# A change to a kernel

A Trainium2 kernel in Tile for eight cores. Each change is traced through the code before it is run; then its result is given, and at the end why.

## The inputs

From the reference program:

~~~python
D_MODEL = 1024
BATCH = 1
SEQ = 256
DEPTH = 1
MEM_LEN = 256
DA_HEADS = 4
DA_QK_DIM = 64
DA_V_DIM = 2 * DA_QK_DIM
DA_QK_WIDTH = DA_HEADS * 2 * DA_QK_DIM
DA_WIDTH = DA_HEADS * DA_V_DIM
Q_BLOCK = 128
HG_HEADS = 4
HG_K = 128
HG_V = 128
HG_WIDTH = HG_HEADS * HG_K
HG_CHUNK = 64
CA_HEADS = 4
CA_DIM = 128
CA_WIDTH = CA_HEADS * CA_DIM
N_BRANCH = 3
IN_WIDTHS = (DA_QK_WIDTH, DA_QK_WIDTH, DA_WIDTH,
             HG_WIDTH, HG_WIDTH, HG_HEADS * HG_V, HG_HEADS * HG_V,
             CA_WIDTH, N_BRANCH * D_MODEL)
IN_TOTAL = sum(IN_WIDTHS)
N_EXPERTS = 16
N_GROUPS = 4
EXPERTS_PER_GROUP = N_EXPERTS // N_GROUPS
TOP_K = 2
D_EXPERT = 512
EPS = 1e-6
kernel_name = "hybrid_diffattn_hgrn2_memxattn_groupmoe"
_drawn_inputs = setup_float32
def setup_float32(seed: int = 0) -> dict:
    key = jax.random.key(0)
    ks = jax.random.split(key, 20)
    f32 = jnp.float32
    D = D_MODEL
    n = lambda k, shape, s: jax.random.normal(k, shape, f32) * s
    return {
        "x": n(ks[0], (BATCH, SEQ, D), 1.0),
        "mem": n(ks[1], (BATCH, MEM_LEN, D), 1.0),
        "g_mix": 1.0 + n(ks[2], (DEPTH, D), 0.02),
        "w_in": n(ks[3], (DEPTH, D, IN_TOTAL), D ** -0.5),
        "da_lambda": n(ks[4], (DEPTH, 4, DA_QK_DIM), 0.1),
        "da_sub_g": 1.0 + n(ks[5], (DEPTH, DA_V_DIM), 0.02),
        "hg_lower_bounds": n(ks[6], (DEPTH, HG_WIDTH), 0.1),
        "hg_out_g": 1.0 + n(ks[7], (DEPTH, HG_V), 0.02),
        "g_mem": 1.0 + n(ks[8], (DEPTH, D), 0.02),
        "w_mem_kv": n(ks[9], (DEPTH, D, 2 * CA_WIDTH), D ** -0.5),
        "w_branch": n(ks[10], (DEPTH, N_BRANCH, DA_WIDTH, D), DA_WIDTH ** -0.5),
        "w_out": n(ks[11], (DEPTH, D, D), 0.5 * D ** -0.5),
        "g_ffn": 1.0 + n(ks[12], (DEPTH, D), 0.02),
        "w_router": n(ks[13], (D, N_EXPERTS), D ** -0.5),
        "router_bias": n(ks[14], (N_EXPERTS,), 0.01),
        "w_exp_gate": n(ks[15], (DEPTH, N_EXPERTS, D, D_EXPERT), D ** -0.5),
        "w_exp_up": n(ks[16], (DEPTH, N_EXPERTS, D, D_EXPERT), D ** -0.5),
        "w_exp_down": n(ks[17], (DEPTH, N_EXPERTS, D_EXPERT, D), 0.5 * D_EXPERT ** -0.5),
        "g_final": 1.0 + n(ks[18], (D,), 0.02),
    }
def setup_float32(seed=0):
    import zlib
    import numpy as np
    out = dict(_drawn_inputs(seed))
    spreads = {}
    factors = {'da_lambda': 58.724,
     'hg_out_g': 20.341,
     'g_mem': 8.0,
     'g_final': 8.447,
     'da_sub_g': 5.471,
     'g_ffn': 3.359}
    for name, (base, spread) in spreads.items():
        noise = np.random.default_rng([zlib.crc32(name.encode()), seed]).standard_normal(out[name].shape)
        drawn = base * np.exp(spread * noise) if base else spread * noise
        out[name] = __import__('jax').numpy.asarray(drawn.astype(out[name].dtype))
    for name, factor in factors.items():
        out[name] = (out[name] * factor).astype(out[name].dtype)
    return out
def setup_inputs():
    return {k: jnp.asarray(v).astype(jnp.bfloat16) for k, v in setup_float32(0).items()}
~~~

## The kernel

This version passes the check below.

~~~python
import numpy as np
from contextlib import ExitStack
from concourse import mybir
import concourse.bass as bass
from concourse.masks import make_identity
BF = mybir.dt.bfloat16
F32 = mybir.dt.float32
U32 = mybir.dt.uint32
ALU = mybir.AluOpType
ACT = mybir.ActivationFunctionType
AX = mybir.AxisListType
GROUPS = [list(range(8))]
EPS = 1e-6
NEG = -1e30
BIG = 1e30
ALL = ("core_a", "core_b", "hbm")
CAP = 64
OFF = 1024
def input_shard_spec():
    return {
        "w_branch": (None, None, None, ALL),
        "w_out": (None, ALL, None),
        "w_exp_gate": (None, ALL, None, None),
        "w_exp_up": (None, ALL, None, None),
        "w_exp_down": (None, ALL, None, None),
    }
SHARE = {"xsrc": "shl8", "w_d0": "hhl8", "w_d1": "shl8", "zs": "xt", "dS": "st", "hs": "st", "gt": "hho8", "ysel": "hE", "xs": "hK", "x2g": "hth", "h2T": "hkk", "aT": "hlf", "x3": "hvv", "PT": "hD", "mgH": "q0"}
def _tables():
    i = np.arange(128)
    s, t = i[:, None], i[None, :]
    cols = [np.eye(128), np.ones((128, 128))]
    for half in (64, 32, 16, 8):
        node = 2 * half
        cols.append((s // node == t // node) & (s % node < half) & (t % node >= half))
    cols.append((s // 8 == t // 8) & (s <= t))
    row = lambda p: p // 64 * 16 + p % 16
    cols.append(row(s) == row(t))
    cols.append(row(s) == np.arange(32)[None, :])
    cols.append(s < t)
    cols.append(t // 16 % 4 == s)
    cols.append(np.broadcast_to(np.arange(CAP)[None, :] - OFF, (128, CAP)))
    shared = np.concatenate([c.astype(np.float32) for c in cols], axis=1)
    percore = np.zeros((8, 128, 517), np.float32)
    for c in range(8):
        h, role = c // 2, c % 2
        if role == 0:
            slope = 2.0 ** (-8.0 * (h + 1) / 4)
            for j in range(2):
                q, k = j * 128 + i[:, None], np.arange(256)[None, :]
                percore[c, :, j * 256:(j + 1) * 256] = np.where(q >= k, -slope * (q - k), NEG)
            percore[c, 0:64, 513] = 0.125
            percore[c, 64:128, 514] = 0.125
        else:
            percore[c, :, 513] = 128 ** -0.5
        percore[c, :, 512] = role
        percore[c, :, 515] = 1 - role
        percore[c, :, 516] = 0.8 * (1 - role)
    return shared, percore
def kernel(tc, ins, outs):
    nc = tc.nc
    out = outs[0]
    shared_np, percore_np = _tables()
    NS = shared_np.shape[1]
    shared_d = nc.inline_tensor(shared_np, name="tab_shared")
    percore_d = nc.inline_tensor(percore_np, name="tab_core")
    pid = nc.partition_id()
    head = pid // 2
    role = pid % 2
    with ExitStack() as ctx:
        cp = ctx.enter_context(tc.sbuf_pool(name="const", bufs=1))
        wp = ctx.enter_context(tc.sbuf_pool(name="wts", bufs=1))
        ap = ctx.enter_context(tc.sbuf_pool(name="act", bufs=1))
        pt = ctx.enter_context(tc.psum_pool(name="pt", bufs=2))
        pm = ctx.enter_context(tc.psum_pool(name="pm", bufs=3))
        pa = ctx.enter_context(tc.psum_pool(name="pa", bufs=3))
        def sb(shape, dt, name):
            return ap.tile(shape, dt, name=name, tag=SHARE.get(name, name))
        ld = nc.sync.dma_start
        x = ins["x"][0]
        mem = ins["mem"][0]
        w_in = ins["w_in"][0].rearrange("(k p) n -> p k n", p=128)
        w_kv = ins["w_mem_kv"][0].rearrange("(k p) n -> p k n", p=128)
        xt = sb([128, 2, 1024], BF, "xt")
        ld(out=xt[:, 0], in_=x[0:128, :])
        gcol = cp.tile([128, 2, 8], BF, name="gcol")
        nc.scalar.dma_start(out=gcol[:, 0, :], in_=ins["g_mix"][0].rearrange("(k p) -> p k", p=128))
        ld(out=xt[:, 1], in_=x[128:256, :])
        cs = cp.tile([128, NS], F32, name="cs")
        def wload(dst, src, off):
            return ld(out=dst, in_=src[:, :, bass.ds(off, 128)])
        def wtile(src, off, name):
            t = wp.tile([128, 8, 128], BF, name=name)
            if src is not None:
                wload(t[:], src, off)
            return t
        w_hf = wtile(w_in, 2048 + head * 128, "w_hf")
        w_hi = wtile(w_in, 2560 + head * 128, "w_hi")
        ld(out=cs[:, 0:256], in_=shared_d[:, 0:256])
        w_hq = wtile(w_in, 1536 + head * 128, "w_hq")
        w_hg = wtile(w_in, 3072 + head * 128, "w_hg")
        w_q = wtile(w_in, head * 128 + role * 3584, "w_q")
        st = sb([128, 2, 1024], BF, "st")
        w_k = wtile(None, 0, "w_k")
        w_v = wtile(None, 0, "w_v")
        for arm in tc.Switch({mybir.EngineType.SP: role}, 2):
            ld(out=st[:], in_=(mem if arm else x).rearrange("(t p) d -> p t d", p=128))
            ld(out=gcol[:, 1, :], in_=ins["g_mem" if arm else "g_mix"][0].rearrange("(k p) -> p k", p=128))
            wload(w_k[:], w_kv if arm else w_in, (0 if arm else 512) + head * 128)
            wload(w_v[:], w_kv if arm else w_in, (512 if arm else 1024) + head * 128)
        pc = cp.tile([128, 517], F32, name="pc")
        ld(out=pc[:], in_=percore_d[bass.ds(pid, 1)].rearrange("o p f -> p (o f)"))
        ld(out=cs[:, 256:], in_=shared_d[:, 256:])
        lamt = cp.tile([128, 4, 64], BF, name="lamt")
        ld(out=lamt[:], in_=ins["da_lambda"][0:1].to_broadcast([128, 4, 64]))
        gd = cp.tile([128, 2], BF, name="gd")
        ld(out=gd[:, 0:1], in_=ins["da_sub_g"][0].rearrange("(p o) -> p o", o=1))
        ld(out=gd[:, 1:2], in_=ins["hg_out_g"][0].rearrange("(p o) -> p o", o=1))
        BR = (1, 0, 2)
        w_gt = [wtile(w_in, 4096 + b * 1024 + pid * 128, f"w_gt{b}") for b in BR]
        w_br = wp.tile([128, 12, 128], BF, name="w_br")
        ld(out=w_br[:], in_=ins["w_branch"][0].rearrange("b (h p) n -> p (b h) n", p=128))
        w_o = wp.tile([128, 1024], BF, name="w_o")
        ld(out=w_o[:], in_=ins["w_out"][0])
        g4 = cp.tile([4, 2, 256], BF, name="g4")
        for j, gv in enumerate((ins["g_ffn"][0], ins["g_final"][:])):
            ld(out=g4[:, j, :], in_=gv.rearrange("(q f) -> q f", q=4))
        w_rt = wp.tile([128, 8, 16], BF, name="w_rt")
        ld(out=w_rt[:], in_=ins["w_router"].rearrange("(k p) e -> p k e", p=128))
        rb = cp.tile([32, 16], BF, name="rb")
        ld(out=rb[:], in_=ins["router_bias"][:].unsqueeze(0).to_broadcast([32, 16]))
        w_g = wp.tile([128, 2, 8, 512], BF, name="w_g")
        w_u = wp.tile([128, 2, 8, 512], BF, name="w_u")
        w_d = []
        chunks = []
        def after(i, j):
            tc.add_manual_dep(i.ins, j.ins.name, mybir.DependencyInfo(mybir.DependencyClass.Sync, mybir.DependencyReason.DATA), reason="pace")
        def wchunk(dst, src, dep=None):
            i = ld(out=dst, in_=src)
            if len(chunks) >= 2:
                after(i, chunks[-2])
            if dep is not None:
                after(i, dep)
            chunks.append(i)
        wsrc = []
        for e in range(2):
            for (wt, nm) in ((w_g, "w_exp_gate"), (w_u, "w_exp_up")):
                v = ins[nm][0, e].rearrange("(k p) n -> p k n", p=128)
                for q in range(2):
                    wsrc.append((wt[:, e, q * 4:q * 4 + 4], v[:, q * 4:q * 4 + 4]))
        def load_next(n, dep=None):
            for _ in range(n):
                if len(chunks) < 8:
                    wchunk(*wsrc[len(chunks)], dep)
                else:
                    e, q = (len(chunks) - 8) // 2, len(chunks) % 2
                    v = ins["w_exp_down"][0, e].rearrange("(k p) n -> p k n", p=128)
                    if q == 0:
                        w_d.append(sb([128, 4, 1024], BF, f"w_d{e}"))
                    wchunk(w_d[e][:, q * 2:q * 2 + 2], v[:, q * 2:q * 2 + 2], dep)
        load_next(6)
        o = 0
        def take(n):
            nonlocal o
            o += n
            return cs[:, o - n:o]
        ident = take(128)
        ones = take(128)
        masks = take(512)
        dmask = take(128)
        bsum = take(128)
        bsum32 = take(32)
        ltri = take(128)
        qsel = take(128)
        iota = take(CAP)
        halfc = pc[:, 512:513]
        yall = [sb([128, 8, 2, 128], BF, n) for n in ("yallH", "yallA0", "yallA1")]
        xrcv = sb([128, 8, 256], F32, "xrcv")
        hall = sb([128, 8, 256], BF, "hall")
        call = sb([128, 2, 16], F32, "call")
        zr = sb([128, 8, 256], BF, "zr")
        oall = [sb([128, 4, 256], BF, f"oall{t}") for t in range(2)]
        shared = [t[:] for t in yall] + [xrcv[:], hall[:], call[:], zr[:]] + [t[:] for t in oall]
        cc = ctx.enter_context(tc.collective(replica_groups=GROUPS, shared_outs=shared, sems=10))
        sems = list(cc.sems)
        def bcast8(dst, src, **pat):
            rs = sems.pop(0)
            inc = cc.remote_dma_broadcast_einops(dst, src, remote_sem=rs, **pat)
            return lambda: cc.wait_inc(rs, inc, acquire=[dst])
        ctx.enter_context(tc.manual_schedule(engines={mybir.EngineType.PE, mybir.EngineType.DVE, mybir.EngineType.Activation, mybir.EngineType.Pool}))
        V, G, A, T = nc.vector, nc.gpsimd, nc.scalar, nc.tensor
        wz = cp.tile([128, 512], BF, name="wz")
        V.memset(wz[:], 0.0)
        identb = cp.tile([128, 128], BF, name="identb")
        make_identity(nc, identb[:])
        mhalf = cp.tile([128, 1], F32, name="mhalf")
        G.memset(mhalf[:], -0.5)
        AT = sb([128, 6, 128], F32, "hAT")
        G.memset(AT[:, 4], 0.0)
        def warm(n):
            psw = pt.tile([128, 512], F32, name="psw", tag="pt")
            for i in range(n):
                T.matmul(psw[:], lhsT=wz[:, 0:128], rhs=wz[:], start=True, stop=True)
        def rsq_ts(dst, ss, n, mul=1.0):
            V.tensor_scalar(out=dst, in0=ss, scalar1=mul / n, scalar2=mul * EPS, op0=ALU.mult, op1=ALU.add)
        def rsq_pow(dst):
            G.tensor_tensor(out=dst, in0=dst, in1=mhalf[0:dst.shape[0]].to_broadcast(list(dst.shape)), op=ALU.pow)
        def gscale(out_, in_, s):
            G.tensor_scalar(out=out_, in0=in_, scalar1=s, scalar2=0.0, op0=ALU.mult, op1=ALU.add)
        def square(src, ss, scale=1.0):
            junk = ap.tile([128, 1024], BF, name="junk", tag="junk", bufs=2)
            n = src.shape[1]
            A.activation(junk[:, 0:n], src, ACT.Square, accum_out=ss, scale=scale)
        class Split:
            def __init__(self, src, hi, lo, g, name):
                self.src, self.hi, self.lo, self.g, self.name = src, hi, lo, g, name
                self.ps, self.prod = {}, []
            def tr(self, j, c):
                self.ps[j, c] = (pa if c else pt).tile([128, 4, 128], BF, name="ps_t", tag="pa" if c else "pt")
                for k in range(c * 4, c * 4 + 4):
                    T.transpose(self.ps[j, c][:, k - c * 4], self.src[:, j, k * 128:(k + 1) * 128], identb[:])
            def mul(self, j, c):
                sl = slice(c * 4, c * 4 + 4)
                if c == 0:
                    self.prod.append(ap.tile([128, 8, 128], F32, name="prod_" + self.name, tag="prod", bufs=2))
                V.tensor_tensor(out=self.prod[j][:, sl], in0=self.ps[j, c][:], in1=self.g[:, sl].unsqueeze(2).to_broadcast([128, 4, 128]), op=ALU.mult)
            def high(self, j, c):
                sl = slice(c * 4, c * 4 + 4)
                A.copy(self.hi[:, sl, j], self.prod[j][:, sl])
            def low(self, j, c, eng):
                sl = slice(c * 4, c * 4 + 4)
                eng.tensor_tensor(out=self.lo[:, sl, j], in0=self.prod[j][:, sl], in1=self.hi[:, sl, j], op=ALU.subtract)
        def mmT(ps, w, a, q):
            for k in range(8):
                T.matmul(ps, lhsT=w[:, k], rhs=a[q][:, k], start=(k == 0 and q == 0), stop=(k == 7 and q == 1))
        def mmN(ps, w, a, j, q):
            for k in range(8):
                T.matmul(ps, lhsT=a[q][:, k] if j is None else a[q][:, k, j], rhs=w[:, k], start=(k == 0 and q == 0 and not j), stop=(k == 7 and q == 1 and j != 0))
        def bc_diag(r, name):
            dg = ap.tile([128, 2, 128], F32, name="dg_" + name, tag="dg", bufs=1)
            for j in range(2):
                gscale(dg[:, j], ident, r[:, j:j + 1])
            return dg
        def bc_mm(dg):
            ps = pt.tile([128, 2, 128], F32, name="ps_bc", tag="pt")
            T.matmul(ps[:], lhsT=ones, rhs=dg[:], start=True, stop=True)
            return ps
        hhl8 = sb([128, 2, 8, 2, 128], BF, "hhl8")
        hx = (hhl8[:, 0], hhl8[:, 1])
        shl8 = sb([128, 2, 8, 2, 128], BF, "shl8")
        hs_ = (shl8[:, 0], shl8[:, 1])
        hho8 = sb([128, 2, 8, 128], BF, "hho8")
        ho = (hho8[:, 0], hho8[:, 1])
        R = sb([128, 2, 128], F32, "R")
        Rf = R[:].rearrange("p a b -> p (a b)")
        Rs = sb([128, 2, 128], F32, "Rs")
        rcol = sb([128, 2], F32, "rcol")
        rs_ = sb([128, 2], F32, "rs_")
        ssx = sb([128, 2], F32, "ssx")
        sss = sb([128, 2], F32, "sss")
        X = Split(xt, hx[0], hx[1], gcol[:, 0], "x")
        Y = Split(st, hs_[0], hs_[1], gcol[:, 1], "s")
        warm(5)
        for j in range(2):
            square(xt[:, j], ssx[:, j:j + 1])
        for j in range(2):
            for c in range(2):
                X.tr(j, c)
                X.mul(j, c)
                X.high(j, c)
        rsq_ts(rcol[:], ssx[:], 1024)
        rsq_pow(rcol[:])
        dgx = bc_diag(rcol, "x")
        for j in range(2):
            for c in range(2):
                X.low(j, c, V)
        for q in range(2):
            V.tensor_copy(out=ho[q], in_=hx[q][:, :, bass.ds(role, 1), :].rearrange("p k o t -> p k (o t)"))
        psf = pm.tile([128, 256], F32, name="ps_f", tag="pm")
        psi = pm.tile([128, 2, 128], F32, name="ps_i", tag="pm")
        mmT(psf[:], w_hf, hx, 0)
        for j in range(2):
            mmN(psi[:, j], w_hi, hx, j, 0)
        mmT(psf[:], w_hf, hx, 1)
        psbx = bc_mm(dgx)
        A.copy(R[:], psbx[:])
        for j in range(2):
            mmN(psi[:, j], w_hi, hx, j, 1)
        Ro = sb([128, 128], F32, "Ro")
        ro = sb([128, 1], F32, "ro")
        z = sb([128, 256], F32, "hz")
        V.tensor_tensor(out=z[:], in0=psf[:], in1=Rf, op=ALU.mult)
        V.tensor_copy(out=Ro[:], in_=R[:, bass.ds(role, 1), :].rearrange("p o t -> p (o t)"))
        V.tensor_copy(out=ro[:], in_=rcol[:, bass.ds(role, 1)])
        th = sb([128, 256], F32, "hth")
        A.activation(th[:], z[:], ACT.Tanh, scale=0.5)
        kk = sb([128, 256], F32, "hkk")
        G.tensor_scalar(out=kk[:], in0=th[:], scalar1=-0.25, scalar2=0.25, op0=ALU.mult, op1=ALU.add)
        kko = sb([128, 128], F32, "hkko")
        G.tensor_copy(out=kko[:], in_=kk[:, bass.ds(role * 128, 128)])
        thc = sb([128, 256], F32, "hthc")
        V.tensor_scalar(out=thc[:], in0=th[:], scalar1=-0.99999988, scalar2=None, op0=ALU.max)
        vv = sb([128, 2, 128], F32, "hvv")
        for j in range(2):
            A.activation(vv[:, j], psi[:, j], ACT.Copy, scale=rcol[:, j:j + 1])
        vo = sb([128, 128], F32, "hvo")
        G.tensor_copy(out=vo[:], in_=vv[:, bass.ds(role, 1), :].rearrange("p o t -> p (o t)"))
        psq_ = pm.tile([128, 128], F32, name="ps_hq", tag="pm")
        for q in range(2):
            mmT(psq_[:], w_hq, ho, q)
        zq = sb([128, 128], F32, "hzq")
        V.tensor_tensor(out=zq[:], in0=psq_[:], in1=Ro[:], op=ALU.mult)
        eq = sb([128, 128], F32, "heq")
        A.activation(eq[:], zq[:], ACT.Tanh, scale=0.5)
        psg_ = pm.tile([128, 128], F32, name="ps_hg", tag="pm")
        for q in range(2):
            mmN(psg_[:], w_hg, ho, None, q)
        for j in range(2):
            for c in range(2):
                Y.tr(j, c)
        gz = sb([128, 128], F32, "hgz")
        V.tensor_scalar(out=gz[:], in0=psg_[:], scalar1=ro[:], scalar2=None, op0=ALU.mult)
        sg = sb([128, 128], F32, "hsg")
        A.activation(sg[:], gz[:], ACT.Tanh, scale=0.5)
        lf = sb([128, 256], F32, "hlf")
        A.activation(lf[:], thc[:], ACT.Ln, bias=0.5, scale=0.5)
        qq = sb([128, 128], F32, "hqq")
        V.scalar_tensor_tensor(out=qq[:], in0=eq[:], scalar=1.0, in1=zq[:], op0=ALU.add, op1=ALU.mult)
        V.scalar_tensor_tensor(out=sg[:], in0=sg[:], scalar=1.0, in1=gz[:], op0=ALU.add, op1=ALU.mult)
        for j in range(2):
            for c in range(2):
                Y.mul(j, c)
                Y.high(j, c)
        for j in range(2):
            square(st[:, j], sss[:, j:j + 1])
        psqa = pm.tile([128, 256], F32, name="ps_q", tag="pm")
        for q in range(2):
            mmT(psqa[:], w_q, hx, q)
        Y.low(0, 0, G)
        Y.low(0, 1, G)
        Y.low(1, 0, V)
        Y.low(1, 1, V)
        q0 = sb([128, 256], F32, "q0")
        V.tensor_tensor(out=q0[:], in0=psqa[:], in1=Rf, op=ALU.mult)
        qm = sb([128, 2, 256], F32, "qm")
        psk = pm.tile([128, 256], F32, name="ps_k", tag="pm")
        psv = pm.tile([128, 2, 128], F32, name="ps_v", tag="pm")
        mmT(psk[:], w_k, hs_, 0)
        for j in range(2):
            mmN(psv[:, j], w_v, hs_, j, 0)
        lfo = sb([128, 128], F32, "hlfo")
        V.tensor_copy(out=lfo[:], in_=lf[:, bass.ds(role * 128, 128)])
        bo = sb([128, 128], F32, "hbo")
        V.tensor_tensor_scan(out=bo[:], data0=lfo[:], data1=lfo[:], initial=0.0, op0=ALU.add, op1=ALU.bypass)
        b1 = sb([128, 128], F32, "hb1")
        V.tensor_tensor_scan(out=b1[:], data0=lf[:, 0:128], data1=lf[:, 0:128], initial=0.0, op0=ALU.add, op1=ALU.bypass)
        D = sb([128, 5, 128], F32, "hD")
        for l, hf in enumerate((64, 32, 16, 8, 4)):
            v = bo[:].rearrange("p (n w) -> p n w", w=max(2 * hf, 8))
            w = v.shape[2]
            (G if l in (0, 2) else V).tensor_tensor(
                out=D[:, l].rearrange("p (n w) -> p n w", w=w), in0=v,
                in1=v[:, :, hf - 1:hf].to_broadcast([128, 128 // w, w]), op=ALU.subtract)
        rsq_ts(rs_[:], sss[:], 1024)
        rsq_pow(rs_[:])
        dgs = bc_diag(rs_, "s")
        for m in range(2):
            gscale(qm[:, m], q0[:], pc[:, 513 + m:514 + m])
        mmT(psk[:], w_k, hs_, 1)
        psbs = bc_mm(dgs)
        for j in range(2):
            mmN(psv[:, j], w_v, hs_, j, 1)
        E = sb([128, 4, 128], F32, "hE")
        Q = sb([128, 6, 128], F32, "hQ")
        K = sb([128, 6, 128], F32, "hK")
        A.activation(D[:, 0:4], D[:, 0:4], ACT.Abs)
        A.copy(Rs[:], psbs[:])
        A.activation(E[:], D[:, 0:4], ACT.Exp, scale=-1.0)
        kT = sb([128, 256], F32, "kT")
        V.tensor_tensor(out=kT[:], in0=psk[:], in1=Rs[:].rearrange("p a b -> p (a b)"), op=ALU.mult)
        A.activation(K[:, 4], D[:, 4], ACT.Exp, scale=-1.0)
        A.activation(K[:, 5], b1[:], ACT.Exp, bias=b1[:, 127:128], scale=-1.0)
        A.activation(Q[:, 4], D[:, 4], ACT.Exp)
        A.activation(Q[:, 5], bo[:], ACT.Exp)
        G.tensor_tensor(out=K[:, 4], in0=K[:, 4], in1=kko[:], op=ALU.mult)
        G.tensor_tensor(out=K[:, 5], in0=K[:, 5], in1=kk[:, 0:128], op=ALU.mult)
        av = sb([128, 2, 128], F32, "av")
        for j in range(2):
            A.activation(av[:, j], psv[:, j], ACT.Copy, scale=rs_[:, j:j + 1])
        gt = sb([128, 3, 256], F32, "gt")
        gq = []
        for b in range(3):
            for q in range(2):
                for k in range(8):
                    gq.append((b, q, k))
        gps = {}
        def gates(n):
            for _ in range(min(n, len(gq))):
                b, q, k = gq.pop(0)
                if q == 0 and k == 0:
                    gps[b] = pm.tile([128, 256], F32, name="ps_gt", tag="pm")
                T.matmul(gps[b][:], lhsT=w_gt[b][:, k], rhs=hx[q][:, k], start=(k == 0 and q == 0), stop=(k == 7 and q == 1))
        def gate_out(b):
            V.tensor_tensor(out=gt[:, b], in0=gps[b][:], in1=Rf, op=ALU.mult)
            A.activation(gt[:, b], gt[:, b], ACT.Tanh, scale=0.5)
        gdf = cp.tile([128, 2], F32, name="gdf")
        G.tensor_scalar(out=gdf[:, 0:1], in0=gd[:, 0:1], scalar1=pc[:, 516:517], scalar2=halfc, op0=ALU.mult, op1=ALU.add)
        gscale(gdf[:, 1:2], gd[:, 1:2], 0.5)
        lp = cp.tile([128, 2, 64], F32, name="lp")
        G.tensor_tensor(out=lp[:], in0=lamt[:, 0:4:2, :], in1=lamt[:, 1:4:2, :], op=ALU.mult)
        lsum = cp.tile([128, 2], F32, name="lsum")
        V.tensor_reduce(out=lsum[:], in_=lp[:], axis=AX.X, op=ALU.add)
        lexp = cp.tile([128, 2], F32, name="lexp")
        A.activation(lexp[:], lsum[:], ACT.Exp)
        nlam = cp.tile([128, 1], F32, name="nlam")
        G.tensor_tensor(out=nlam[:], in0=lexp[:, 1:2], in1=lexp[:, 0:1], op=ALU.subtract)
        G.tensor_scalar(out=nlam[:], in0=nlam[:], scalar1=1.0, scalar2=-0.2, op0=ALU.mult, op1=ALU.add)
        gscale(nlam[:], nlam[:], pc[:, 515:516])
        S = sb([128, 2, 2, 256], F32, "dS")
        mx = sb([128, 2, 2], F32, "dmx")
        l2 = sb([128, 2, 2], F32, "dl2")
        psS = []
        for j in range(2):
            gates(4)
            psS.append(pa.tile([128, 2, 256], F32, name="psS", tag="pa"))
            for m in range(2):
                T.matmul(psS[j][:, m], lhsT=qm[:, m, j * 128:(j + 1) * 128], rhs=kT[:], start=True, stop=True)
        V.tensor_tensor(out=Q[:, 0:4], in0=E[:], in1=qq[:].unsqueeze(1).to_broadcast([128, 4, 128]), op=ALU.mult)
        V.tensor_tensor(out=K[:, 0:4], in0=E[:], in1=kko[:].unsqueeze(1).to_broadcast([128, 4, 128]), op=ALU.mult)
        for j in range(2):
            V.tensor_tensor(out=S[:, j], in0=psS[j][:], in1=pc[:, j * 256:(j + 1) * 256].unsqueeze(1).to_broadcast([128, 2, 256]), op=ALU.add)
            V.tensor_reduce(out=mx[:, j], in_=S[:, j], axis=AX.X, op=ALU.max, negate=True)
            for m in range(2):
                A.activation(S[:, j, m], S[:, j, m], ACT.Exp, bias=mx[:, j, m:m + 1], accum_out=l2[:, j, m:m + 1])
        gates(4)
        psA = pa.tile([128, 4, 128], F32, name="psA", tag="pa")
        for l in range(4):
            T.matmul(psA[:, l], lhsT=K[:, l], rhs=Q[:, l], start=True, stop=True)
        V.tensor_tensor(out=Q[:, 4], in0=Q[:, 4], in1=qq[:], op=ALU.mult)
        V.scalar_tensor_tensor(out=Q[:, 5], in0=Q[:, 5], scalar=halfc, in1=qq[:], op0=ALU.mult, op1=ALU.mult)
        gates(4)
        psB = pa.tile([128, 2, 128], F32, name="psB", tag="pa")
        for l in range(2):
            T.matmul(psB[:, l], lhsT=K[:, 4 + l], rhs=Q[:, 4 + l], start=True, stop=True)
        V.tensor_tensor(out=AT[:, 0:4], in0=psA[:], in1=masks.rearrange("p (a b) -> p a b", a=4), op=ALU.mult)
        V.copy_predicated(AT[:, 4], dmask.bitcast(U32), psB[:, 0])
        A.copy(AT[:, 5], psB[:, 1])
        gates(8)
        pso = pa.tile([128, 128], F32, name="pso", tag="pa")
        for l in range(6):
            T.matmul(pso[:], lhsT=AT[:, l], rhs=vv[:, 0] if l == 5 else vo[:], start=(l == 0), stop=(l == 5))
        li = sb([128, 2, 2], F32, "dli")
        V.reciprocal(li[:], l2[:])
        rat = sb([128, 2], F32, "drat")
        V.scalar_tensor_tensor(out=rat[:], in0=li[:, :, 1], scalar=nlam[:], in1=l2[:, :, 0], op0=ALU.mult, op1=ALU.mult)
        pvt = pa.tile([128, 2, 2, 128], F32, name="pvt", tag="pa")
        PT = sb([128, 2, 2, 128], F32, "PT")
        for j in range(2):
            V.scalar_tensor_tensor(out=S[:, j, 0], in0=S[:, j, 1], scalar=rat[:, j:j + 1], in1=S[:, j, 0], op0=ALU.mult, op1=ALU.add)
        ssh = sb([128, 1], F32, "ssh")
        square(pso[:], ssh[:])
        for j in range(2):
            for c in range(2):
                T.transpose(pvt[:, j, c], S[:, j, 0, c * 128:(c + 1) * 128], ident)
        rsq_ts(ssh[:], ssh[:], 128)
        rsq_pow(ssh[:])
        V.tensor_copy(out=PT[:, 0], in_=pvt[:, 0])
        A.copy(PT[:, 1], pvt[:, 1])
        gates(6)
        gate_out(0)
        yb = sb([128, 128], F32, "yb")
        V.scalar_tensor_tensor(out=yb[:], in0=pso[:], scalar=ssh[:], in1=sg[:], op0=ALU.mult, op1=ALU.mult)
        pvo = pa.tile([128, 2, 128], F32, name="pvo", tag="pa")
        for j in range(2):
            for c in range(2):
                T.matmul(pvo[:, j], lhsT=PT[:, j, c], rhs=av[:, c], start=(c == 0), stop=(c == 1))
        ysrc = sb([128, 3, 2, 128], BF, "ysrc")
        psth = pa.tile([128, 128], F32, name="psth", tag="pa")
        T.transpose(psth[:], yb[:], ident)
        A.activation(ysrc[:, 0, 0], psth[:], ACT.Copy, scale=gdf[:, 1:2])
        ssa = sb([128, 2], F32, "ssa")
        for j in range(2):
            square(pvo[:, j], ssa[:, j:j + 1], scale=li[:, j, 0:1])
        V.scalar_tensor_tensor(out=ysrc[:, 0, 1], in0=psth[:], scalar=gdf[:, 1:2], in1=ysrc[:, 0, 0], op0=ALU.mult, op1=ALU.subtract)
        got_h = bcast8(yall[0][:], ysrc[:, 0], repeat="R p h f -> S p R h f")
        rsq_ts(ssa[:], ssa[:], 128)
        rsq_pow(ssa[:])
        gates(10)
        gate_out(1)
        V.tensor_scalar(out=ssa[:], in0=ssa[:], scalar1=pc[:, 515:516], scalar2=halfc, op0=ALU.mult, op1=ALU.add)
        V.tensor_tensor(out=ssa[:], in0=ssa[:], in1=li[:, :, 0], op=ALU.mult)
        ya = sb([128, 2, 128], F32, "ya")
        A.activation(ya[:, 0], pvo[:, 0], ACT.Copy, scale=ssa[:, 0:1])
        V.tensor_scalar(out=ya[:, 1], in0=pvo[:, 1], scalar1=ssa[:, 1:2], scalar2=None, op0=ALU.mult)
        psta = pa.tile([128, 2, 128], F32, name="psta", tag="pa")
        for j in range(2):
            T.transpose(psta[:, j], ya[:, j], ident)
        A.activation(ysrc[:, 1:3, 0], psta[:], ACT.Copy, scale=gdf[:, 0:1])
        V.scalar_tensor_tensor(out=ysrc[:, 1:3, 1], in0=psta[:], scalar=gdf[:, 0:1], in1=ysrc[:, 1:3, 0], op0=ALU.mult, op1=ALU.subtract)
        got_a = [bcast8(yall[1 + j][:], ysrc[:, 1 + j], repeat="R p h f -> S p R h f") for j in range(2)]
        gates(48)
        gate_out(2)
        qselb = cp.tile([4, 128], BF, name="qselb")
        G.tensor_copy(out=qselb[:], in_=qsel[0:4])
        ident4 = cp.tile([128, 128], BF, name="ident4")
        gscale(ident4[:], ident, 0.25)
        w_rf = wp.tile([128, 8, 16], F32, name="w_rf")
        G.tensor_copy(out=w_rf[:], in_=w_rt[:])
        rbp = cp.tile([32, 16], F32, name="rbp")
        G.tensor_scalar(out=rbp[:], in0=rb[:], scalar1=1.0, scalar2=0.5, op0=ALU.mult, op1=ALU.add)
        m1 = sb([32, 8], F32, "m1")
        G.memset(m1[:], NEG)
        ltrib = cp.tile([128, 128], BF, name="ltrib")
        G.tensor_copy(out=ltrib[:], in_=ltri)
        onesb = cp.tile([128, 128], BF, name="onesb")
        G.tensor_copy(out=onesb[:], in_=ones)
        offb = cp.tile([128, 128], BF, name="offb")
        gscale(offb[:], ident, -float(OFF))
        psq = pt.tile([128, 512], F32, name="psq", tag="pt")
        T.matmul(psq[:], lhsT=qselb[:], rhs=g4[:].rearrange("q j f -> q (j f)"), start=True, stop=True)
        gPf = cp.tile([128, 2, 256], F32, name="gPf")
        A.copy(gPf[:].rearrange("p j f -> p (j f)"), psq[:])
        pso_ = []
        for t in range(2):
            for c in range(2):
                ps = (pa if t else pm).tile([128, 512], F32, name=f"ps_o{t}{c}", tag="pa" if t else "pm")
                T.matmul(ps[:], lhsT=ident4[:], rhs=xt[:, t, c * 512:(c + 1) * 512], start=True, stop=False)
                pso_.append(ps)
        got_h()
        psb = pt.tile([128, 2, 128], F32, name="ps_b", tag="pt")
        for h in range(4):
            for q in range(2):
                T.matmul(psb[:], lhsT=w_br[:, 4 + h], rhs=yall[0][:, 2 * h:2 * h + 2, q, :],
                         start=(h == 0 and q == 0), stop=(h == 3 and q == 1))
        mgH = sb([128, 256], F32, "mgH")
        V.scalar_tensor_tensor(out=mgH[:], in0=gt[:, 0], scalar=1.0, in1=psb[:].rearrange("p a b -> p (a b)"), op0=ALU.add, op1=ALU.mult)
        xsrc = sb([128, 2, 1024], F32, "xsrc")
        A2A = dict(rearrange="R (S a) (q f) -> S (q a) R f", sizes={"S": 8, "a": 16, "q": 4, "f": 256})
        psbs_ = []
        for t in range(2):
            got_a[t]()
            psbs_.append(pt.tile([128, 2, 128], F32, name="ps_b", tag="pt"))
            for b in range(2):
                for h in range(4):
                    for q in range(2):
                        bm = T.matmul(psbs_[t][:, b], lhsT=w_br[:, b * 8 + h], rhs=yall[1 + t][:, 2 * h + b, q, :],
                                      start=(h == 0 and q == 0), stop=(h == 3 and q == 1))
        load_next(1, bm)
        got_x = []
        for t in range(2):
            tsl = slice(t * 128, (t + 1) * 128)
            mg = sb([128, 3, 128], F32, f"mg{t}")
            V.scalar_tensor_tensor(out=mg[:, 0:2], in0=gt[:, 1:3, tsl], scalar=1.0, in1=psbs_[t][:], op0=ALU.add, op1=ALU.mult)
            V.tensor_tensor(out=mg[:, 2], in0=mg[:, 0], in1=mgH[:, tsl], op=ALU.add)
            V.tensor_tensor(out=mg[:, 2], in0=mg[:, 2], in1=mg[:, 1], op=ALU.add)
            mhl = sb([128, 2, 128], BF, f"mhl{t}")
            A.copy(mhl[:, 0], mg[:, 2])
            V.tensor_tensor(out=mhl[:, 1], in0=mg[:, 2], in1=mhl[:, 0], op=ALU.subtract)
            for q in range(2):
                for c in range(2):
                    T.matmul(pso_[t * 2 + c][:], lhsT=mhl[:, q], rhs=w_o[:, c * 512:(c + 1) * 512], start=False, stop=(q == 1))
            V.tensor_scalar(out=xsrc[:, t, 0:512], in0=pso_[t * 2][:], scalar1=0.5, scalar2=None, op0=ALU.mult)
            A.activation(xsrc[:, t, 512:1024], pso_[t * 2 + 1][:], ACT.Copy, scale=0.5)
            got_x.append(bcast8(xrcv[t * 64:(t + 1) * 64], xsrc[:, t], **A2A))
        warm(7)
        for g in got_x:
            g()
        xs = sb([128, 2, 256], F32, "xs")
        x2 = sb([128, 256], F32, "x2")
        psx = pm.tile([128, 256], F32, name="psx", tag="pm")
        for r in range(3):
            T.matmul(psx[:], lhsT=ident, rhs=xrcv[:, r], start=(r == 0), stop=(r == 2))
        load_next(2, V.tensor_tensor(out=xs[:], in0=xrcv[:, 3:5], in1=xrcv[:, 5:7], op=ALU.add))
        V.tensor_tensor(out=xs[:, 0], in0=xs[:, 0], in1=xrcv[:, 7], op=ALU.add)
        V.tensor_tensor(out=xs[:, 0], in0=xs[:, 0], in1=xs[:, 1], op=ALU.add)
        V.tensor_tensor(out=x2[:], in0=psx[:], in1=xs[:, 0], op=ALU.add)
        ss2 = sb([128, 1], F32, "ss2")
        square(x2[:], ss2[:])
        x2g = sb([128, 256], F32, "x2g")
        V.tensor_tensor(out=x2g[:], in0=x2[:], in1=gPf[:, 0], op=ALU.mult)
        pst = pa.tile([128, 2, 128], F32, name="ps_ht", tag="pa")
        for c in range(2):
            T.transpose(pst[:, c], x2g[:, c * 128:(c + 1) * 128], ident)
        psn = pt.tile([128, 2], F32, name="psn", tag="pt")
        T.matmul(psn[0:32, 1:2], lhsT=bsum32, rhs=ss2[:], start=True, stop=True)
        T.matmul(psn[:, 0:1], lhsT=bsum, rhs=ss2[:], start=True, stop=True)
        r32 = sb([32, 1], F32, "r32")
        h2T = sb([128, 2, 4, 32], F32, "h2T")
        perm = lambda c: (h2T[:, c].rearrange("p q (t a) -> p q t a", t=2), pst[:, c].rearrange("p (t q a) -> p q t a", t=2, q=4))
        A.copy(*perm(0))
        rsq_ts(r32[:], psn[0:32, 1:2], 1024, mul=4.0)
        rsq_pow(r32[:])
        A.copy(*perm(1))
        r2 = sb([128, 1], F32, "r2")
        rsq_ts(r2[:], psn[:, 0:1], 1024)
        rsq_pow(r2[:])
        psl = pt.tile([32, 16], F32, name="psl", tag="pt")
        n = 0
        for c in range(2):
            for q in range(4):
                T.matmul(psl[:], lhsT=h2T[:, c, q], rhs=w_rf[:, q * 2 + c], start=(n == 0), stop=(n == 7))
                n += 1
        sc = sb([32, 16], F32, "sc")
        A.activation(sc[:], psl[:], ACT.Tanh, scale=r32[:])
        nr32 = sb([32, 1], F32, "nr32")
        V.tensor_scalar(out=nr32[:], in0=r32[:], scalar1=-2.0, scalar2=None, op0=ALU.mult)
        sel = sb([32, 4, 4], F32, "sel")
        i_sel = V.scalar_tensor_tensor(out=sel[:].rearrange("p a b -> p (a b)"), in0=sc[:], scalar=0.5, in1=rbp[:], op0=ALU.mult, op1=ALU.add)
        se = sb([32, 4, 4], F32, "se")
        sef = se[:].rearrange("p a b -> p (a b)")
        A.activation(sef, psl[:], ACT.Exp, scale=nr32[:])
        V.tensor_reduce(out=m1[:, 0:4], in_=sel[:], axis=AX.X, op=ALU.max)
        h2b = sb([128, 256], BF, "h2b")
        A.activation(h2b[:], x2g[:], ACT.Copy, scale=r2[:])
        got_hall = bcast8(hall[:], h2b[:], repeat="R (b a) f -> S (R a) b f", sizes={"a": 16, "b": 8})
        V.tensor_scalar(out=sef, in0=sef, scalar1=1.0, scalar2=None, op0=ALU.add)
        sel2 = sb([32, 4, 4], F32, "sel2")
        V.match_replace(out=sel2[:].rearrange("p a b -> p (a b)"), in_to_replace=m1[:], in_values=sel[:].rearrange("p a b -> p (a b)"), imm_value=NEG)
        V.reciprocal(sef, sef)
        m2 = sb([32, 4], F32, "m2")
        V.tensor_reduce(out=m2[:], in_=sel2[:], axis=AX.X, op=ALU.max)
        gs = sb([32, 4], F32, "gs")
        V.tensor_tensor(out=gs[:], in0=m1[:, 0:4], in1=m2[:], op=ALU.add)
        eqm = sb([32, 4, 4], F32, "eqm")
        V.tensor_tensor(out=eqm[:], in0=sel[:], in1=m2[:].unsqueeze(2).to_broadcast([32, 4, 4]), op=ALU.is_ge)
        gm = sb([32, 1], F32, "gm")
        V.tensor_reduce(out=gm[:], in_=gs[:], axis=AX.X, op=ALU.max)
        V.tensor_tensor(out=eqm[:], in0=eqm[:], in1=se[:], op=ALU.mult)
        wsum = sb([32, 4], F32, "wsum")
        V.tensor_reduce(out=wsum[:], in_=eqm[:], axis=AX.X, op=ALU.add)
        V.tensor_scalar(out=wsum[:], in0=wsum[:], scalar1=1e-36, scalar2=None, op0=ALU.max)
        V.reciprocal(wsum[:], wsum[:])
        V.scalar_tensor_tensor(out=wsum[:], in0=gs[:], scalar=gm[:], in1=wsum[:], op0=ALU.is_ge, op1=ALU.mult)
        cw = sb([32, 4, 4], F32, "cw")
        V.tensor_tensor(out=cw[:], in0=eqm[:], in1=wsum[:].unsqueeze(2).to_broadcast([32, 4, 4]), op=ALU.mult)
        got_call = bcast8(call[:], cw[:].rearrange("p a b -> p (a b)"), repeat="R (t a) e -> S (R a) t e", sizes={"a": 16, "t": 2})
        got_hall()
        got_call()
        mskb = sb([128, 2, 2], BF, "mskb")
        i_cmy = V.tensor_scalar(out=mskb[:], in0=call[:, :, bass.ds(pid * 2, 2)], scalar1=0.0, scalar2=None, op0=ALU.is_gt)
        load_next(3, i_cmy)
        cmyb = sb([128, 2, 2], BF, "cmyb")
        V.tensor_copy(out=cmyb[:], in_=call[:, :, bass.ds(pid * 2, 2)])
        psp = pt.tile([128, 2, 2], F32, name="psp", tag="pt")
        T.matmul(psp[:], lhsT=ltrib[:], rhs=mskb[:], start=True, stop=False)
        T.matmul(psp[:], lhsT=offb[:], rhs=mskb[:], start=False, stop=False)
        T.matmul(psp[:, 1], lhsT=onesb[:], rhs=mskb[:, 0], start=False, stop=True)
        sel1 = sb([128, 2, 2, CAP], BF, "sel1")
        V.tensor_tensor(out=sel1[:].rearrange("p t e c -> p (t e) c"), in0=iota.unsqueeze(1).to_broadcast([128, 4, CAP]),
                        in1=psp[:].rearrange("p t e -> p (t e)").unsqueeze(2).to_broadcast([128, 4, CAP]), op=ALU.is_equal)
        zs = sb([128, 2, 1024], BF, "zs")
        hv = hall[:].rearrange("p (t q) f -> p t (q f)", t=2)
        hs = sb([128, 8, 2, CAP], BF, "hs")
        for c in range(2):
            ps = pm.tile([128, 4, 128], F32, name="ps_g", tag="pm")
            for k in range(4):
                for t in range(2):
                    T.matmul(ps[:, k], lhsT=hv[:, t, (c * 4 + k) * 128:(c * 4 + k + 1) * 128], rhs=sel1[:, t], start=(t == 0), stop=(t == 1))
            (A.copy if c else V.tensor_copy)(hs[:, c * 4:c * 4 + 4].rearrange("p a b c -> p (a b c)"), ps[:].rearrange("p a b -> p (a b)"))
        pst2 = pt.tile([128, 2, 128], BF, name="ps_sc", tag="pt")
        for t in range(2):
            T.transpose(pst2[:, t], sel1[:, t].rearrange("p e c -> p (e c)"), identb[:])
        psw_ = pt.tile([128, 1], F32, name="ps_cw", tag="pt")
        for e in range(2):
            for t in range(2):
                T.matmul(psw_[e * CAP:(e + 1) * CAP, :], lhsT=sel1[:, t, e], rhs=cmyb[:, t, e:e + 1], start=(t == 0), stop=(t == 1))
        scT = sb([128, 2, 128], BF, "scT")
        V.tensor_copy(out=scT[:], in_=pst2[:])
        wslot = sb([128, 1], F32, "wslot")
        V.tensor_copy(out=wslot[:], in_=psw_[:])
        aT = sb([128, 2, 4, CAP], BF, "aT")
        ysel = sb([128, 1024], BF, "ysel")
        psd = [pm.tile([128, 512], F32, name=f"ps_d{c}", tag="pm") for c in range(2)]
        for e in range(2):
            psg = pa.tile([128, 2, 4, CAP], F32, name="psg", tag="pa")
            for j, wt in enumerate((w_g, w_u)):
                for f in range(4):
                    for k in range(8):
                        T.matmul(psg[:, j, f], lhsT=wt[:, e, k, f * 128:(f + 1) * 128], rhs=hs[:, k, e], start=(k == 0), stop=(k == 7))
            ex = ap.tile([128, 4, CAP], F32, name="ex", tag="ex", bufs=2)
            A.activation(ex[:], psg[:, 0], ACT.Silu)
            V.tensor_tensor(out=aT[:, e], in0=ex[:], in1=psg[:, 1], op=ALU.mult)
        for c in range(2):
            for e in range(2):
                for f in range(4):
                    T.matmul(psd[c][e * CAP:(e + 1) * CAP, :], lhsT=aT[:, e, f], rhs=w_d[e][:, f, c * 512:(c + 1) * 512], start=(f == 0), stop=(f == 3))
            if c:
                A.activation(ysel[:, 512:1024], psd[c][:], ACT.Copy, scale=wslot[:])
            else:
                V.tensor_scalar(out=ysel[:, 0:512], in0=psd[c][:], scalar1=wslot[:], scalar2=None, op0=ALU.mult)
        for c in range(2):
            for t in range(2):
                ps = pa.tile([128, 512], F32, name="ps_z", tag="pa")
                T.matmul(ps[:], lhsT=scT[:, t], rhs=ysel[:, c * 512:(c + 1) * 512], start=True, stop=True)
                (A.copy if t else V.tensor_copy)(zs[:, t, c * 512:(c + 1) * 512], ps[:])
        got_z = bcast8(zr[:], zs[:].rearrange("p t d -> p (t d)"), rearrange="R (S a) (b f) -> S (b a) R f", sizes={"S": 8, "a": 16, "b": 8, "f": 256})
        warm(7)
        got_z()
        psz = pm.tile([128, 256], F32, name="psz", tag="pm")
        for r in range(8):
            T.matmul(psz[:], lhsT=identb[:], rhs=zr[:, r], start=(r == 0), stop=(r == 7))
        x3 = sb([128, 256], F32, "x3")
        V.tensor_tensor(out=x3[:], in0=psz[:], in1=x2[:], op=ALU.add)
        ss3 = sb([128, 1], F32, "ss3")
        square(x3[:], ss3[:])
        psn3 = pt.tile([128, 1], F32, name="psn3", tag="pt")
        T.matmul(psn3[:], lhsT=bsum, rhs=ss3[:], start=True, stop=True)
        r3 = sb([128, 1], F32, "r3")
        rsq_ts(r3[:], psn3[:], 1024)
        rsq_pow(r3[:])
        ob = sb([128, 256], BF, "ob")
        V.scalar_tensor_tensor(out=ob[:], in0=x3[:], scalar=r3[:], in1=gPf[:, 1], op0=ALU.mult, op1=ALU.mult)
        got_o = [bcast8(oall[t][:], ob[t * 64:(t + 1) * 64], repeat="R (b a) f -> S (R a) b f", sizes={"a": 16, "b": 4}) for t in range(2)]
        for t in range(2):
            got_o[t]()
            (nc.scalar if t else nc.sync).dma_start(out=out[0][t * 128:(t + 1) * 128], in_=oall[t][:].rearrange("p q f -> p (q f)"))
~~~

## The check

Each version is built for the chip and then run in the instruction-level simulator with its race detector on. The run must end, and the outputs must be finite and agree with the reference within bounds. A version can fail by a data race, a semaphore race, a deadlock, NaN or inf, wrong values, a read of memory that it has not written, or a refusal by the build. The simulator fills memory that was never written with NaN and refuses most reads of bytes that still belong to an earlier tile. Tile gives a tile its slot at its first write; tiles of one tag take their slots in the order in which the code first writes them, while other ready work may be reordered; a deadlock over slots is found when the kernel is built.

## Change 1, to the kernel above

~~~diff
--- before.py
+++ after.py
@@ -644,54 +644,80 @@
         T.matmul(psp[:], lhsT=ltrib[:], rhs=mskb[:], start=True, stop=False)
         T.matmul(psp[:], lhsT=offb[:], rhs=mskb[:], start=False, stop=False)
         T.matmul(psp[:, 1], lhsT=onesb[:], rhs=mskb[:, 0], start=False, stop=True)
-        sel1 = sb([128, 2, 2, CAP], BF, "sel1")
-        V.tensor_tensor(out=sel1[:].rearrange("p t e c -> p (t e) c"), in0=iota.unsqueeze(1).to_broadcast([128, 4, CAP]),
-                        in1=psp[:].rearrange("p t e -> p (t e)").unsqueeze(2).to_broadcast([128, 4, CAP]), op=ALU.is_equal)
+        cnt = sb([1, 2, 2], F32, "cnt")
+        psc = pa.tile([1, 2, 2], F32, name="psc", tag="pa")
+        T.matmul(psc[:], lhsT=onesb[:, 0:1], rhs=mskb[:], start=True, stop=True)
         zs = sb([128, 2, 1024], BF, "zs")
         hv = hall[:].rearrange("p (t q) f -> p t (q f)", t=2)
+        sel1 = sb([128, 2, 2, CAP], BF, "sel1")
         hs = sb([128, 8, 2, CAP], BF, "hs")
-        for c in range(2):
-            ps = pm.tile([128, 4, 128], F32, name="ps_g", tag="pm")
-            for k in range(4):
-                for t in range(2):
-                    T.matmul(ps[:, k], lhsT=hv[:, t, (c * 4 + k) * 128:(c * 4 + k + 1) * 128], rhs=sel1[:, t], start=(t == 0), stop=(t == 1))
-            (A.copy if c else V.tensor_copy)(hs[:, c * 4:c * 4 + 4].rearrange("p a b c -> p (a b c)"), ps[:].rearrange("p a b -> p (a b)"))
-        pst2 = pt.tile([128, 2, 128], BF, name="ps_sc", tag="pt")
-        for t in range(2):
-            T.transpose(pst2[:, t], sel1[:, t].rearrange("p e c -> p (e c)"), identb[:])
-        psw_ = pt.tile([128, 1], F32, name="ps_cw", tag="pt")
-        for e in range(2):
-            for t in range(2):
-                T.matmul(psw_[e * CAP:(e + 1) * CAP, :], lhsT=sel1[:, t, e], rhs=cmyb[:, t, e:e + 1], start=(t == 0), stop=(t == 1))
         scT = sb([128, 2, 128], BF, "scT")
-        V.tensor_copy(out=scT[:], in_=pst2[:])
         wslot = sb([128, 1], F32, "wslot")
-        V.tensor_copy(out=wslot[:], in_=psw_[:])
         aT = sb([128, 2, 4, CAP], BF, "aT")
         ysel = sb([128, 1024], BF, "ysel")
-        psd = [pm.tile([128, 512], F32, name=f"ps_d{c}", tag="pm") for c in range(2)]
-        for e in range(2):
-            psg = pa.tile([128, 2, 4, CAP], F32, name="psg", tag="pa")
-            for j, wt in enumerate((w_g, w_u)):
-                for f in range(4):
-                    for k in range(8):
-                        T.matmul(psg[:, j, f], lhsT=wt[:, e, k, f * 128:(f + 1) * 128], rhs=hs[:, k, e], start=(k == 0), stop=(k == 7))
-            ex = ap.tile([128, 4, CAP], F32, name="ex", tag="ex", bufs=2)
-            A.activation(ex[:], psg[:, 0], ACT.Silu)
-            V.tensor_tensor(out=aT[:, e], in0=ex[:], in1=psg[:, 1], op=ALU.mult)
-        for c in range(2):
+        def moe_pass(slot, between=None):
+            V.tensor_tensor(out=sel1[:].rearrange("p t e c -> p (t e) c"), in0=iota.unsqueeze(1).to_broadcast([128, 4, CAP]),
+                            in1=slot.rearrange("p t e -> p (t e)").unsqueeze(2).to_broadcast([128, 4, CAP]), op=ALU.is_equal)
+            for c in range(2):
+                ps = pm.tile([128, 4, 128], F32, name="ps_g", tag="pm")
+                for k in range(4):
+                    for t in range(2):
+                        T.matmul(ps[:, k], lhsT=hv[:, t, (c * 4 + k) * 128:(c * 4 + k + 1) * 128], rhs=sel1[:, t], start=(t == 0), stop=(t == 1))
+                (A.copy if c else V.tensor_copy)(hs[:, c * 4:c * 4 + 4].rearrange("p a b c -> p (a b c)"), ps[:].rearrange("p a b -> p (a b)"))
+            pst2 = pt.tile([128, 2, 128], BF, name="ps_sc", tag="pt")
+            for t in range(2):
+                T.transpose(pst2[:, t], sel1[:, t].rearrange("p e c -> p (e c)"), identb[:])
+            psw_ = pa.tile([128, 1], F32, name="ps_cw", tag="pa")
             for e in range(2):
-                for f in range(4):
-                    T.matmul(psd[c][e * CAP:(e + 1) * CAP, :], lhsT=aT[:, e, f], rhs=w_d[e][:, f, c * 512:(c + 1) * 512], start=(f == 0), stop=(f == 3))
-            if c:
-                A.activation(ysel[:, 512:1024], psd[c][:], ACT.Copy, scale=wslot[:])
-            else:
-                V.tensor_scalar(out=ysel[:, 0:512], in0=psd[c][:], scalar1=wslot[:], scalar2=None, op0=ALU.mult)
-        for c in range(2):
-            for t in range(2):
-                ps = pa.tile([128, 512], F32, name="ps_z", tag="pa")
-                T.matmul(ps[:], lhsT=scT[:, t], rhs=ysel[:, c * 512:(c + 1) * 512], start=True, stop=True)
-                (A.copy if t else V.tensor_copy)(zs[:, t, c * 512:(c + 1) * 512], ps[:])
+                for t in range(2):
+                    T.matmul(psw_[e * CAP:(e + 1) * CAP, :], lhsT=sel1[:, t, e], rhs=cmyb[:, t, e:e + 1], start=(t == 0), stop=(t == 1))
+            V.tensor_copy(out=scT[:], in_=pst2[:])
+            V.tensor_copy(out=wslot[:], in_=psw_[:])
+            extra = between() if between else None
+            psd = [pm.tile([128, 512], F32, name=f"ps_d{c}", tag="pm") for c in range(2)]
+            for e in range(2):
+                psg = pa.tile([128, 2, 4, CAP], F32, name="psg", tag="pa")
+                for j, wt in enumerate((w_g, w_u)):
+                    for f in range(4):
+                        for k in range(8):
+                            T.matmul(psg[:, j, f], lhsT=wt[:, e, k, f * 128:(f + 1) * 128], rhs=hs[:, k, e], start=(k == 0), stop=(k == 7))
+                ex = ap.tile([128, 4, CAP], F32, name="ex", tag="ex", bufs=2)
+                A.activation(ex[:], psg[:, 0], ACT.Silu)
+                V.tensor_tensor(out=aT[:, e], in0=ex[:], in1=psg[:, 1], op=ALU.mult)
+            for c in range(2):
+                for e in range(2):
+                    for f in range(4):
+                        T.matmul(psd[c][e * CAP:(e + 1) * CAP, :], lhsT=aT[:, e, f], rhs=w_d[e][:, f, c * 512:(c + 1) * 512], start=(f == 0), stop=(f == 3))
+                if c:
+                    A.activation(ysel[:, 512:1024], psd[c][:], ACT.Copy, scale=wslot[:])
+                else:
+                    V.tensor_scalar(out=ysel[:, 0:512], in0=psd[c][:], scalar1=wslot[:], scalar2=None, op0=ALU.mult)
+            for c in range(2):
+                for t in range(2):
+                    z_ = zs[:, t, c * 512:(c + 1) * 512]
+                    ps = pa.tile([128, 512], F32, name="ps_z", tag="pa")
+                    T.matmul(ps[:], lhsT=scT[:, t], rhs=ysel[:, c * 512:(c + 1) * 512], start=True, stop=True)
+                    if between is None:
+                        V.tensor_tensor(out=z_, in0=ps[:], in1=z_, op=ALU.add)
+                    else:
+                        (A.copy if t else V.tensor_copy)(z_, ps[:])
+            return extra
+        def overflow():
+            V.tensor_copy(out=slots[:], in_=psp[:])
+            V.tensor_copy(out=cnt[:], in_=psc[:])
+            V.tensor_tensor(out=cnt[:, 0], in0=cnt[:, 0], in1=cnt[:, 1], op=ALU.add)
+            V.tensor_scalar(out=over[:], in0=cnt[:, 0], scalar1=float(CAP) + 0.5, scalar2=None, op0=ALU.is_ge)
+            V.tensor_tensor(out=over[:, 0:1], in0=over[:, 0:1], in1=over[:, 1:2], op=ALU.max)
+            return {e: nc.engines[e].value_load(over[0:1, 0:1], min_val=0, max_val=1) for e in
+                    (mybir.EngineType.PE, mybir.EngineType.DVE, mybir.EngineType.Activation)}
+        slots = sb([128, 2, 2], F32, "slots")
+        over = sb([1, 2], mybir.dt.int32, "over")
+        more = moe_pass(psp[:], overflow)
+        for arm in tc.Switch(more, 2):
+            if arm:
+                for _ in range(256 // CAP - 1):
+                    V.tensor_scalar(out=slots[:], in0=slots[:], scalar1=-float(CAP), scalar2=None, op0=ALU.add)
+                    moe_pass(slots[:])
         got_z = bcast8(zr[:], zs[:].rearrange("p t d -> p (t d)"), rearrange="R (S a) (b f) -> S (b a) R f", sizes={"S": 8, "a": 16, "b": 8, "f": 256})
         warm(7)
         got_z()
~~~

### Trace

1. The hunk, in order.
 - `sel1` and its `is_equal` move out of line. New `cnt` [1,2,2] F32 (SBUF) and `psc` [1,2,2] F32 (tag "pa"), written by one matmul of `onesb[:, 0:1]` on `mskb`.
 - The gather, expert and scatter code becomes `moe_pass(slot, between=None)`. `psw_` moves from tag "pt" to "pa".
 - The scatter end either copies into `zs` or adds to it, depending on `between`.
 - `overflow()` fills `slots`, `cnt` and `over` and loads `over[0:1, 0:1]` into a register on PE, DVE and Activation.
 - New SBUF tiles `slots` [128,2,2] F32 and `over` [1,2] int32. Then `tc.Switch(more, 2)`, whose arm 1 runs three more passes. No collective semaphore is added.

2. Count matmul. `onesb[:, 0:1]` is [128,1] and `mskb` is [128,2,2], so K=128, M=1, N=4 and the output is [1,2,2]. `onesb` is written by `G.tensor_copy(out=onesb[:], in_=ones)` long before. `mskb` is laid out (t, e), from `call[:, :, bass.ds(pid * 2, 2)]`. `start=True, stop=True` makes a closed group. Does its bit clear hurt the open `psp` group? The `psp` group has already ended in queue order, and `psc` is in another pool, so another bank. The Trainium skill's PSUM page confines the clear to the bank holding the output. Closed.

3. Overflow arithmetic. `cnt[:, 0]` is [1,2], the counts of the first 128 tokens for experts 0 and 1; adding `cnt[:, 1]` gives totals. `is_ge` against 64.5 yields 1 for 65 or more. Slots 0..63 fit in `CAP` = 64, so a count of 64 gives 0 and 65 gives 1. The int32 output receives exactly 0 or 1. The `max` in place on `over[:, 0:1]` leaves 0 or 1, inside `min_val=0, max_val=1`. All inputs are SBUF starting at partition 0; the two copies out of PSUM have one PSUM input each and 4-byte dtypes.

4. Who writes before the reads? `overflow` closes over `slots` and `over`, which are assigned after the `def` but before `more = moe_pass(psp[:], overflow)`. No Python name is missing. `slots` is fully written by `V.tensor_copy(out=slots[:], in_=psp[:])`; `cnt` by its copy; both columns of `over` by the `tensor_scalar`. Nothing unwritten is read.

5. Tag "pt", 2 slots. First pass: `psp` holds one, `pst2` takes the other. `psp` is last read by the `slots` copy. If `psw_` were still in "pt", its first write would need `psp` free, while the `slots` copy comes after `wslot` copied `psw_` on DVE: a cycle. Does that cycle exist here? `psw_ = pa.tile([128, 1], F32, name="ps_cw", tag="pa")` takes it out of "pt", so it does not. The later three `pst2` tiles and `psw` of `warm(7)` find `psp` released.

6. Tag "pa", 3 slots. Earlier owners are the two `ps_o1c` (read into `xsrc`) and `pst` (read by `perm`), all read before this point. Then `psc`, `psw_`, `psg` e=0, `psg` e=1, four `ps_z`. `psg` e=0 takes the third slot; `psg` e=1 can take the slot of `psc` or `psw_`, both released by DVE copies that precede the expert loop. `ps_z` 0 and 1 use slots freed by those and by the `aT` multiplication. In the arm the chain is `psw_`, `psg`, `psg`, four `ps_z`, each with its reader written before the third-next allocation. No cycle.

7. Tag "pm", 3 slots: `ps_g` 0, `ps_g` 1, `psd` 0, `psd` 1 per pass. `psd` 1 can take the slot of a `ps_g`; both are copied into `hs` before the expert matmuls. `psz` after the switch needs a free slot; the readers of the `ps_g` and `psd` tiles, the `hs` copies and the `ysel` writers, are all written before it. Closed on both paths.

8. Engine order around the loads. PE: `psc`, gather, transposes, `psw_`, load of `over`, `psg`. DVE: `is_equal`, `hs` c=0, `scT`, `wslot`, `slots`, `cnt`, `over`, load, then `aT`. Activation: `hs` c=1, load, Silu. PE's load waits for DVE's `over`, which stands behind DVE's reads of `psp`, `ps_g` 0, `pst2`, `psw_` and `psc`, all written earlier by PE. No wait leads back. DVE's own load after its `max` is a read after write that the automatic DRAIN after each DVE op would not cover, by the skill's VectorE page; both are accesses to one Tile tile, and Tile generates the semaphores from its access history.

9. Slot arithmetic in the arm. A selected token of rank s has `psp` = s − 1024; `iota` runs from −1024 to −961. Rank 0 matches in pass 0. After one subtraction rank 64 is −1024 and matches; rank 0 is −1088 and does not. After three subtractions ranks 192..255 match. Could an unselected token match? Its value is between 0 and 256, at least −192 at the end, far above −961. All values are small integers in fp32, so `is_equal` is exact. `256 // CAP - 1` = 3 extra passes cover 256 tokens.

10. Operands in the arm. `slot` and `iota` are both SBUF starting at partition 0, so the two-quadrant hazard is absent. `z_` add: `in0=ps[:]` PSUM, `in1=z_` SBUF, one PSUM input, bf16 output to SBUF, elementwise in place with equal access patterns. A low-precision refusal? It is an elementwise add rather than a reduction, and `low` already writes bf16 from a `tensor_tensor`. First-pass `zs` halves with t=1 are written by Activation and reread by DVE on the same tile, a tracked dependency. Rows of tokens not in the extra pass have zero columns in `sel1`, so their add is 0; unused slots give `hs` = 0, Silu(0)·0 = 0, finite.

11. Overwrites across passes. `sel1`, `hs`, `scT`, `wslot`, `aT`, `ysel` are one tile each, rewritten in place; readers of the former pass are on PE, Activation or DVE, and Tile tracks WAR. `w_d[e]` and `w_g` are not overwritten after the first pass: the calls of `load_next` before it load 6+1+2+3 = 12 chunks, which is all of them.

12. The switch. Arm 1 uses T, A and V only, exactly the three engines in `more`; no Pool or DMA instruction is within it. Could engines disagree about the arm? All three load the same word, and nothing writes `over` later. Arm 0 is empty; the earlier switch has two full arms, so an empty one rests on the builder. `got_z` reads `zs` after the switch, so its issuer must follow DVE's adds if taken and the first-pass copies if not. That join is Tile's, whose `If` treats the inside as one unit; no printed line contradicts it. Whether `nc.engines[...]` and a switch inside `manual_schedule` are accepted cannot be read from these lines.

13. Collectives. Cores may take different arms, so a core can be late to send `zs`. `zr` receives from all eight and `got_z` waits for the full increment; no other remote traffic reuses `zr`. Late arrival costs time only. Ten broadcasts still use ten semaphores.

14. Space: `slots`, `cnt` and `over` add at most a few dozen bytes per partition each; growth is small.

15. Weighing. No wrong slot, cycle, unwritten read or illegal operand was found. If no expert exceeds 64 tokens, the result is that of the former code; otherwise dropped tokens are restored. The riskiest new access is the three register loads of `over` steering a switch around `zs`; it is closed by the DVE write of both columns before the loads and by `over` never being rewritten. The remaining doubt is the builder's handling of the switch. Forecast: it passes.

Verdict before the run: it passes the check (chance of passing: 72 in 100).

### Result

The version passed the check.

## Why change 1 passed

A near version deadlocked:

~~~text
concourse.bass_interp.DeadlockException: Deadlock detected!
Tile ps_sc_930 (needed by I-931, InstMatmult from kernel.py::669) is waiting for a slot of tag 'pt' of pool 'pt' (bufs=2); all of that tag's slots are held by psc_898, psp_893.
If the tiles on a line above must be live at the same time, raise bufs= for their tag or give some of them another tag.
Core 0, ins I-932, InstMatmult from kernel.py::669 deadlocked waiting for instruction I-931, InstMatmult from kernel.py::669 to start in instruction I-932
Core 0, ins I-934, InstMatmult from kernel.py::673 deadlocked waiting for instruction I-931, InstMatmult from kernel.py::669 to start in instruction I-934
[cut]
~~~

From that version to this one:

~~~diff
--- before.py
+++ after.py
@@ -646,5 +646,5 @@
         T.matmul(psp[:, 1], lhsT=onesb[:], rhs=mskb[:, 0], start=False, stop=True)
         cnt = sb([1, 2, 2], F32, "cnt")
-        psc = pt.tile([1, 2, 2], F32, name="psc", tag="pt")
+        psc = pa.tile([1, 2, 2], F32, name="psc", tag="pa")
         T.matmul(psc[:], lhsT=onesb[:, 0:1], rhs=mskb[:], start=True, stop=True)
         zs = sb([128, 2, 1024], BF, "zs")
@@ -668,5 +668,5 @@
             for t in range(2):
                 T.transpose(pst2[:, t], sel1[:, t].rearrange("p e c -> p (e c)"), identb[:])
-            psw_ = pt.tile([128, 1], F32, name="ps_cw", tag="pt")
+            psw_ = pa.tile([128, 1], F32, name="ps_cw", tag="pa")
             for e in range(2):
                 for t in range(2):
~~~

The place most easily broken is the two-slot "pt" tag. `psp` holds one slot from its first matmul, and in the new code its last read is `V.tensor_copy(out=slots[:], in_=psp[:])` inside `overflow`, which runs only after `pst2` and `psw_` have been filled and copied out.

That leaves one "pt" slot for the stretch between. The near version also put `psc` there. Its reader, `V.tensor_copy(out=cnt[:], in_=psc[:])`, stands in `overflow` too, so neither slot could be released before the transposes into `pst2`. The message says exactly this: `ps_sc_930` waits for tag 'pt', whose slots "are held by psc_898, psp_893".

Here `psc = pa.tile([1, 2, 2], F32, name="psc", tag="pa")` leaves the second "pt" slot to `pst2`. `psw_` moves to "pa" as well: in "pt" it would need the slot of `psp` or of `pst2`. The copy of `pst2` into `scT` needs only the transposes, which PE issues before the `psw_` matmuls, so the slot of `pst2` could come free and the code shows no second cycle; moving `psc` alone was not run. "pa" has three slots, and `psc`, `psw_` and the first `psg` fit. The rule on slots comes from the message and from `bufs=2` and `bufs=3` in the code.

On a chip. No chip run of this version is shown, and a pass in the simulator leaves that open.

The trace in hindsight. The forecast was right. Steps 5 and 6 bear on it: step 5 gave the two "pt" slots to `psp` and `pst2`, and step 6 counted `psc`, `psw_` and `psg` into three "pa" slots. Neither asked what `psc` in "pt" would do, which is the near version's printed failure.

Step 5 is false in "its first write would need `psp` free" and in the cycle drawn from it: the slot of `pst2` would serve as well, and DVE's copy of `pst2` into `scT` comes before its copy of `psw_` and does not need it. Step 13 is loose in "`got_z` waits for the full increment": `cc.wait_inc` only declares the count, and it is the later reads of `zr`, by the `psz` matmuls, that wait for it.

Step 12 left the builder's acceptance of `nc.engines[...]` and of a switch with an empty arm open; the pass settles that both build. Whether arm 1 was taken in the run is not printed, so the arithmetic of the extra passes rests on the code.

To carry over. When a change delays the last read of a PSUM tile, recount its tag's slots over the whole longer span, including any new tile whose reader is delayed to the same place.
